# A change to a kernel

A Trainium2 kernel in raw Bass. Each change is traced through the code before it is run; then its result is given, and at the end why.

## The inputs

From the reference program:

~~~python
D_MODEL = 1024
BATCH = 1
SEQ = 512
DEPTH = 1
D_CONV = D_MODEL
CONV_WIDTH = 3
N_HEADS = 16
HEAD_DIM = 64
D_ATTN = N_HEADS * HEAD_DIM
ATTN_PATTERNS = ((128, 1), (512, 4), (2048, 16))
QB = 128
IN_COLS = 4 * D_CONV + 4 * D_ATTN + 2 * D_MODEL
EPS = 1e-6
NEG_INF = -1e30
FORCE_SCORE = 1e9
ROPE_THETA = 500000.0
Q_BLOCK = 128
A_HEADS = 8
A_KV_HEADS = 2
A_HEAD_DIM = 64
A_ROPE_DIM = A_HEAD_DIM // 4
CMP_LEN = 32
CMP_STRIDE = 16
CMP_HIDDEN = 256
SLC_LEN = 64
SLC_TOPK = 16
WINDOW = 512
A_WIDTH = A_HEADS * A_HEAD_DIM
A_KV_WIDTH = A_KV_HEADS * A_HEAD_DIM
B_HEADS = 8
Q_LORA = 256
KV_LORA = 128
B_NOPE = 64
B_ROPE = 32
B_V = 64
B_QK = B_NOPE + B_ROPE
B_WIDTH = B_HEADS * B_V
MIX_WIDTH = A_WIDTH + B_WIDTH
IN_SIZES = (A_WIDTH, A_KV_WIDTH, A_KV_WIDTH, A_KV_WIDTH, A_KV_WIDTH, A_KV_WIDTH, A_KV_WIDTH,
            3 * A_HEADS, Q_LORA, KV_LORA, B_ROPE)
IN_WIDTH = sum(IN_SIZES)
P_HEADS = 8
N_KEYS = 128
N_EXPERTS = N_KEYS * N_KEYS
P_KEY_DIM = 256
P_TOPK = 16
def setup_inputs(seed=0):
    out = dict(first_inputs(seed))
    for name, value in second_inputs(seed + 1).items():
        if name != "x":
            out[name + "_2"] = value
    return out
def setup_inputs(seed=0):
    import zlib
    import numpy as np
    out = dict(_drawn_inputs(seed))
    spreads = {}
    factors = {'norm_g': 3.433,
     'b_merge': 8.0,
     'norm1_gain_2': 3.031,
     'nsa_q_gain_2': 8.0,
     'nsa_kc_gain_2': 8.0,
     'nsa_ks_gain_2': 8.0,
     'nsa_kw_gain_2': 8.0,
     'mla_q_lora_gain_2': 5.789,
     'mla_kv_lora_gain_2': 5.125,
     'mla_q_gain_2': 6.065,
     'mla_k_gain_2': 5.643,
     'out_gain_a_2': 5.417,
     'out_gain_b_2': 5.332,
     'norm2_gain_2': 8.0,
     'peer_w_q_2': 5.375,
     'peer_sub_keys_2': 5.353,
     'peer_u_2': 5.925,
     'peer_v_2': 5.339}
    for name, (base, spread) in spreads.items():
        noise = np.random.default_rng([zlib.crc32(name.encode()), seed]).standard_normal(out[name].shape)
        drawn = base * np.exp(spread * noise) if base else spread * noise
        out[name] = __import__('jax').numpy.asarray(drawn.astype(out[name].dtype))
    for name, factor in factors.items():
        out[name] = (out[name] * factor).astype(out[name].dtype)
    return out
~~~

## The kernel

This version passes the check below. Parts that the changes do not touch are left out, as marked.

~~~python
from contextlib import ExitStack
import concourse.bass as bass
import numpy as np
from concourse import mybir
F32 = mybir.dt.float32
F32R = mybir.dt.float32r
I32 = mybir.dt.int32
U32 = mybir.dt.uint32
ALU = mybir.AluOpType
ACT = mybir.ActivationFunctionType
AX = mybir.AxisListType.X
P = 128
T = 512
TT = T // P
D = 1024
KC = D // P
EPS = 1e-6
NEG = -1e30
LOWEST = -3e38
# ... lines 20 to 26 left out
J_V = J_U + P
GROUPS = 16
GJ = 8
JOBS = J_V + GROUPS * GJ
# ... lines 31 to 34 left out
RING = 4
AHEAD = 2
LATE = 3
N_CMP = 31
CMP_LEN = 32
CMP_STRIDE = 16
QOFF = [0, 128, 384, 768]
# ... lines 42 to 47 stand in the diff
def _consts():
    parts, at = [], 0
# ... lines 50 to 62 left out
    for base in (0, 64):
# ... lines 64 to 77 left out
    for base in (0, 64):
# ... lines 79 to 93 left out
CONSTS = _consts()
# ... lines 95 to 105 left out
class Job:
    def __init__(self, m, i=0, per=RING):
        assert per % RING == 0
        self.n = i * per + m
        self.turn = i * (per // RING) + m // RING
        self.slot = m % RING
        self.parts = (m, i, per)
    def ahead(self, by=AHEAD):
        m, i, per = self.parts
        return Job(m + by, i, per)
def two_layer_kernel(nc, tiles, x_t, consts, gains, alibi, positions, cmp_w1, cmp_w2, w_uq, w_ukv,
                     sub_keys, gates_dram, acts_dram, out):
    ctx = ExitStack()
    with ctx:
        def sem(name):
# ... lines 121 to 127 stand in the diff
        raw = at("raw", 0, [P, RING, D])
        whi = at("whi", 16 * KB, [P, RING, D], F32R)
        wlo = at("wlo", 32 * KB, [P, RING, D], F32R)
        res = at("res", 48 * KB, [P, KC, T])
        act_hi = at("act_hi", 64 * KB, [P, KC, T], F32R)
        act_lo = at("act_lo", 80 * KB, [P, KC, T], F32R)
        place = 96 * KB
        con = at("con", place, [P, CONSTS.shape[1]])
        place = (place + CONSTS.shape[1] * 4 + 31) // 32 * 32
        gain = at("gain", place, [P, N_GAIN])
        place += N_GAIN * 4
        place = (place + 31) // 32 * 32
        def cols(name, n, dt=F32):
            nonlocal place
            t = at(name, place, [P, n], dt)
            place += (n * 4 + 31) // 32 * 32
            return t
        half_b = cols("half_b", 16)
# ... lines 146 to 157 stand in the diff
        prod = at("prod", place, [P, T + 2])
# ... lines 159 to 170 stand in the diff
        ya_lo = at("ya_lo", R + 48 * KB, [P, KC, T], F32R)
# ... lines 172 to 178 left out
        bias = at("bias", A0 + 26 * KB, [P, 2, T])
# ... lines 180 to 198 left out
        ksw = at("ksw", R + 44 * KB, [P, 2, T])
        vsw = at("vsw", R + 48 * KB, [P, 2, T])
        qh = at("qh", R + 52 * KB, [P, 4, T])
# ... lines 202 to 211 left out
        hid = at("hid", R + 72 * KB, [P, 4, 2 * N_CMP])
        hid_rows = at("hid_rows", R + 74 * KB, [P, 2, 256])
        vtb = at("vtb", R + 97.75 * KB, [P, 2, TT, P])
# ... lines 215 to 217 left out
        mv = at("mv", R + 10 * KB, [P, TT, T])
# ... lines 219 to 227 stand in the diff
        pq = at("pq", R + 32 * KB, [P, 16, T])
# ... lines 229 to 252 left out
        bank = [ctx.enter_context(nc.psum_tensor(f"bank{i}", [P, T], F32)) for i in range(8)]
        def k(name, rows=slice(0, P), cols=None):
            a, b = CONST[name]
            return con[rows, a:b] if cols is None else con[rows, a + cols.start:a + cols.stop]
# ... lines 257 to 259 left out
        ident, ones = k("ident"), k("ones")
# ... lines 261 to 280 left out
        stored = sem("stored")
        named = {}
        def S(name):
            if name not in named:
                named[name] = sem(name)
            return named[name]
# ... lines 287 to 290 left out
        def make_lo(dve, j):
            dve.wait_ge(hi_made, j.n + 1)
            dve.tensor_tensor(wlo[:, j.slot, :], raw[:, j.slot, :], whi[:, j.slot, :].bitcast(F32),
                              ALU.subtract).then_inc(lo_made, 1)
        def multiply(pe, j, hi, lo, before=None, chunks=range(KC)):
            if chunks[0] == 0:
                pe.wait_ge(lo_made, j.n + 1 + RING)
                pe.wait_ge(taken[j.slot], j.turn + 1)
# ... lines 299 to 310 left out
        def was_taken(eng, j):
# ... lines 312 to 386 stand in the diff
            if tt:
                pe.wait_ge(S("sel_copied"), tt)
            for n in range(3):
                last = turn(pe, bank[4][:, n * P:(n + 1) * P], sel[:, n, :, :].rearrange("p h k -> p (h k)"), ident)
# ... lines 391 to 393 left out
        def _(sp):
# ... lines 395 to 413 left out
        def _(pool):
# ... lines 415 to 485 left out
        def _(pe):
# ... lines 487 to 608 left out
            def rotate(r_, rows, w, x):
                if r_ >= 2:
                    pe.wait_ge(S("rot_used"), r_ - 1)
                pe.matmul(bank[4 + r_ % 2][rows, :], w, x, start=True, stop=True).then_inc(S("rot_made"), 1)
# ... lines 613 to 620 left out
            for kv in range(2):
                pe.wait_ge(S("hid_made"), kv + 1)
                for half in range(2):
                    last = turn(pe, bank[kv][:, 256 + 64 * half:256 + 64 * half + 2 * N_CMP],
                                        hid_rows[0:2 * N_CMP, kv, half * P:(half + 1) * P],
                                        k("ident", slice(0, 2 * N_CMP), slice(0, 2 * N_CMP)))
                last.then_inc(S("hid_turned"), 1)
# ... lines 628 to 641 stand in the diff
            row_unit(3, 6, high)
            pe.wait_ge(S("latents"), 3)
            row_unit(4, 2, low)
# ... lines 645 to 651 stand in the diff
            rotate(5, all_, k("rot64"), ksw[:, 1, :])
# ... lines 653 to 658 left out
            pe.matmul(bank[3][:, 320:320 + N_CMP], k("rot64"), kcr[:, :], start=True, stop=True).then_inc(S("kc_rot"), 1)
# ... lines 660 to 683 left out
            for p in range(20):
# ... lines 685 to 687 left out
                if 2 <= p < 10:
                    rotate(6 + p - 2, rot_rows, k("rot32", rot_rows), mq[rot_rows, p - 2, :])
                if p == 12:
                    pe.wait_ge(S("kr_scaled"), 1)
                    rotate(14, rot_rows, k("rot32", rot_rows), krg[rot_rows, :])
# ... lines 693 to 699 stand in the diff
                    pe.wait_ge(S("mk_normed"), h - 1)
# ... lines 701 to 714 stand in the diff
                    last.then_inc(sums_made, 1)
            pe.wait_ge(S("means_made"), 4)
# ... lines 717 to 727 stand in the diff
                multiply(pe, Job(J_E + m), act_hi, act_lo, chunk_normed(2 * KC), range(4, KC))
            for m in range(4, KC):
                multiply(pe, Job(J_E + m), act_hi, act_lo)
            for m, chunk in enumerate((0, 6, 7)):
                pe.wait_ge(*((S("sq_added"), 15) if m == 0 else (sq_made, 3 * KC + chunk + 1)))
# ... lines 733 to 794 left out
        def _(act):
# ... lines 796 to 818 left out
            def exps(c, e):
                act.wait_ge(negmax_made, c * 2 + e + 1)
                for qt in range(TT):
                    s = slice(QOFF[qt], QOFF[qt] + QW[qt])
                    act.activation(prob[:, e, s], prob[:, e, s], ACT.Exp, bias=negmax[:, 4 * e + qt:4 * e + qt + 1],
                                   accum_out=den[:, 4 * e + qt:4 * e + qt + 1]).then_inc(probs_exp, 1)
# ... lines 825 to 869 left out
            with act.Fori(0, 4) as i:
                def J(m):
                    return Job(J_B + m, i, 8)
                for h in range(2):
# ... lines 874 to 876 left out
                    act.activation(tg[:, 0, :], bank[0][:, :], ACT.Tanh, scale=0.5,
                                   bias=half_b[:, bass.ds(i * 2 + h, 1)]).then_inc(taken[0], 1)
# ... lines 879 to 881 left out
                    act.activation(tg[:, 1, :], bank[2][:, :], ACT.Tanh, scale=0.5,
                                   bias=half_b[:, bass.ds(i * 2 + h + 8, 1)]).then_inc(taken[2], 1)
                    act.wait_ge(merged, i * 2 + h + 1)
                    act.activation(mg_hi[:, bass.ds(i * 2 + h, 1), :], m1[:, :], ACT.Copy,
                                   scale=0.5).then_inc(mghi_made, 1)
# ... lines 887 to 898 left out
            def copy(dst, src, sm, scale=1.0):
                act.activation(dst, src, ACT.Copy, scale=scale).then_inc(sm, 1)
            def square(dst, src, sm):
                act.activation(dst, src, ACT.Square).then_inc(sm, 1)
            def rotary_tables():
# ... lines 904 to 907 left out
                for j in range(2):
                    act.wait_ge(S("rope_made"), 2 * j + 2)
                    act.activation(rope[:, 2 * j, :], angle_abs[:, j, :], ACT.Sin, scale=-1.0,
                                   bias=k("half_pi")).then_inc(S("rope_made"), 1)
            for m in range(14):
# ... lines 913 to 925 left out
                elif m == 3:
                    act.activation(krg[0:32, :], krg[0:32, :], ACT.Tanh, scale=0.5).then_inc(done, 1)
# ... lines 928 to 942 left out
            for kv in range(2):
                act.wait_ge(S("hid_turned"), kv + 1)
                copy(hid[:, 2 * kv:2 * kv + 2, :],
                     bank[kv][:, 256:384].rearrange("p (h n) -> p h n", h=2)[:, :, 0:2 * N_CMP], S("hid_copied"))
# ... lines 947 to 953 stand in the diff
# ... lines 954 to 963 left out
                else:
# ... lines 965 to 1022 stand in the diff
                copy(act_hi[:, c, :], o_a[:, c, :] if c < 4 else o_b[:, c - 4, :], hi_act)
# ... lines 1024 to 1038 left out
            def activation_of(j, turn):
                act.wait_ge(acts_stored[(j.slot - J_U) % RING], turn * 16 + 16)
# ... lines 1041 to 1111 left out
            def group(g2, slot, last=False):
# ... lines 1113 to 1119 left out
            with act.Fori(0, GROUPS // 2 - 1) as g2:
                group(g2, 0)
# ... lines 1122 to 1131 stand in the diff
            dve.sem_inc(scores_masked, 1)
# ... lines 1133 to 1140 left out
            def reciprocal_of(n, slot):
                dve.wait_ge(roots_made, n)
                dve.reciprocal(rrow[:, slot, :], rrow[:, slot, :]).then_inc(S("newton"), 1)
# ... lines 1144 to 1170 left out
            def mask_scores(c, e):
# ... lines 1172 to 1174 left out
                for qt in range(TT):
                    b, col = QBANK[qt]
                    dve.tensor_tensor_reduce(out=prob[:, e, QOFF[qt]:QOFF[qt] + QW[qt]],
# ... lines 1178 to 1180 left out
                                             accum_out=mx[:, 4 * e + qt:4 * e + qt + 1]).then_inc(scores_masked, 1)
# ... lines 1182 to 1331 left out
            for m in range(1, 14):
# ... lines 1333 to 1339 left out
                if m == 7:
                    dve.wait_ge(S("rope_made"), 6)
                    dve.wait_ge(S("shifted"), 32)
                    for kv in range(2):
                        for grp in range(2):
# ... lines 1345 to 1348 left out
                            pos = gain[:, at0:at0 + CMP_LEN // 2].unsqueeze(2).broadcast_to((P, CMP_LEN // 2, N_CMP))
# ... lines 1350 to 1355 stand in the diff
            dve.wait_ge(ssq_made, 1)
            def by_tile(t, a, b):
                return t.rearrange("p (t n) -> p t n", t=TT)[:, :, a:b]
            for a, b, width in ((0, 12, 64), (12, 13, 256), (13, 14, 128)):
                dve.tensor_scalar(by_tile(ms[:, 0:64], a, b), by_tile(bank[7][:, 0:64], a, b), 1.0 / width, EPS,
                                  ALU.mult, ALU.add).then_inc(ms_made, 1)
# ... lines 1362 to 1408 left out
                dve.tensor_scalar(diag[0:N_CMP, grp, 0:N_CMP], k("ident", slice(0, N_CMP), slice(0, N_CMP)),
                                  rstd[0:N_CMP, grp:grp + 1], None, ALU.mult).then_inc(diag_made, 1)
# ... lines 1411 to 1420 left out
            dve.tensor_tensor(kc_tmp[:, :], bank[3][:, 320:320 + N_CMP], at_ends(1), ALU.mult).then_inc(S("kc_step"), 1)
            dve.tensor_tensor(kcr[:, :], kcr[:, :], at_ends(0), ALU.mult).then_inc(S("kc_step"), 1)
            dve.wait_ge(S("kc_step"), 2)
            dve.tensor_tensor(kcr[:, :], kcr[:, :], kc_tmp[:, :], ALU.add).then_inc(S("kc_roped"), 1)
            r96 = slice(64, 96)
            for h in range(8):
                if h == 7:
                    dve.wait_ge(S("mla_sums_made"), 8)
                    dve.tensor_scalar(by_tile(ms[:, 0:64], 0, 8), by_tile(bank[6][:, 128:192], 0, 8), 1.0 / 96, EPS,
                                      ALU.mult, ALU.add).then_inc(ms_made, 1)
# ... lines 1431 to 1433 left out
            dve.tensor_scalar(krg[r96, :], krg[r96, :], g("mk", 0, r96), None, ALU.mult).then_inc(S("kr_scaled"), 1)
            dve.wait_ge(S("kr_scaled"), 1)
            apply_rope(14, krg[r96, :], r96, 1)
            dve.wait_ge(S("mla_sums_made"), 16)
# ... lines 1438 to 1471 stand in the diff
            dve.wait_ge(S("kr_spread"), 1)
            for h in range(9):
                if h < 8:
                    diag_unit(6 + h, 8 + h)
                if h:
                    dve.wait_ge(row_made, 7 + h)
# ... lines 1478 to 1530 stand in the diff
                make_act_lo(o_a[:, c, :], 2 * KC, c)
            invert(5, 1)
            split_activations(lambda kc: (o_b[:, kc - 4, :], o_b[:, kc - 4, :]), "out", 1, 2 * KC, 4, 4)
            for m in range(8):
                j = Job(J_E + m)
                result_of(dve, j)
                dve.tensor_tensor(res[:, m, :], res[:, m, :], bank[j.slot][:, :], ALU.add).then_inc(taken[j.slot], 1)
# ... lines 1538 to 1557 left out
            step = S("route_step")
# ... lines 1559 to 1704 left out
    part = {n: w_in[8 * j:8 * j + 8] for j, n in enumerate("xc bg cg zc q k v za gc ga".split())}
# ... lines 1706 to 1709 left out
    cut = np.cumsum([0, 512, 128, 128, 128, 128, 128, 128, 24, 256, 128, 32])
    q, kc, vc, ks, vs, kw, vw, gt, cq, ckv, kr = (w2[:, cut[j]:cut[j + 1]] for j in range(11))
    order = [h for c in range(4) for h in (c, c + 4)]
    qh = q.reshape(D, 8, 64)[:, order].reshape(D, 512)
# ... lines 1714 to 1772 left out
~~~

## The check

Each version is built for the chip and then run in the instruction-level simulator with its race detector on. The run must end, and the outputs must be finite and agree with the reference within bounds. A version can fail by a data race, a semaphore race, a deadlock, NaN or inf, wrong values, a read of memory that it has not written, or a refusal by the build. The simulator fills memory that was never written with NaN and refuses most reads of bytes that still belong to an earlier tile. The race detector takes semaphore waits and drains, with what follows from them, as order. Queue order serves between TensorE's matmuls and transposes, except in the row-tile case below; on another engine it does not order a compute instruction's write after an earlier compute instruction's read, whatever the distance. It also counts as data races, when nothing orders them, two engines on one PSUM bank and 32-partition quadrant, reads included; two matmuls from different row tiles of one tiling mode into one bank and quadrant; and two Pool instructions in which different Q7 cores both read or both write the same 16 partitions, the cores being counted from each operand's start partition. A wait on an engine's compute instruction covers its earlier compute instructions. Most reads of SBUF or PSUM bytes last written under another tensor's name are refused, padding included.

## Change 1, to the kernel above

~~~diff
--- before.py
+++ after.py
@@ -42,6 +42,9 @@
 QW = [128, 256, 384, 512]
 QALL = 1280
 QBANK = [(0, 0), (0, 128), (1, 0), (2, 0)]
+PAIR_STEPS = [[(0, 0), (1, 128)], [(2, 0)], [(3, 0)]]
+PAIR_AT = [(0, 384), (384, 384), (768, 512)]
+MASKED = [4, 6, 8]
 SCALE_A = 64.0 ** -0.5
 SCALE_B = 96.0 ** -0.5
 CONST = {}
@@ -121,7 +124,7 @@
             return ctx.enter_context(nc.semaphore(name))
         KB = 1024
         base = nc.sbuf_base if isinstance(nc.sbuf_base, int) else 0
-        base = (base + 63) // 64 * 64
+        base = (base + 255) // 256 * 256
         def at(name, place, shape, dt=F32):
             return nc.alloc_sbuf_tensor_at(name, shape, dt, offset=base + int(place))
         ROW = 2 * KB
@@ -146,12 +149,12 @@
         neg_half = cols("neg_half", 64)
         ms = cols("ms", 64)
         rstd = cols("rstd", 64)
-        mx = cols("mx", 24)
+        mx = cols("mx", 32)
         negmax = cols("negmax", 24)
         waited = cols("waited", 2)
-        den = cols("den", 24)
-        inv = cols("inv", 24)
-        factor = cols("factor", 24)
+        den = cols("den", 32)
+        inv = cols("inv", 32)
+        factor = cols("factor", 32)
         rq_a = cols("rq_a", 32)
         rq_b = cols("rq_b", 32)
         gate = cols("gate", TT * 24)
@@ -159,12 +162,12 @@
         m1 = at("m1", place, [P, T])
         cprob = cols("cprob", 2 * P)
         kcr = cols("kcr", N_CMP)
-        kc_sq = cols("kc_sq", N_CMP)
-        kc_tmp = cols("kc_tmp", N_CMP)
+        kc_sq = cprob[:, 0:N_CMP]
+        kc_tmp = cprob[:, 32:32 + N_CMP]
         vcs = cols("vcs", P)
         w2s = at("w2s", place, [P, 2, 2, 64])
         place += 1024
-        R = (place + 31) // 32 * 32
+        R = (place + 63) // 64 * 64
         yc_hi = at("yc_hi", R, [P, KC, T], F32R)
         yc_lo = at("yc_lo", R + 16 * KB, [P, KC, T], F32R)
         ya_hi = at("ya_hi", R + 32 * KB, [P, KC, T], F32R)
@@ -219,9 +222,11 @@
         sqb = at("sqb", R + 18 * KB, [P, 2, T])
         mq = at("mq", 64 * KB, [P, 8, T])
         mk = at("mk", 80 * KB, [P, 8, T])
-        prob3 = at("prob3", R + 18 * KB, [P, 3, QALL])
-        probT2 = at("probT2", R + 60 * KB, [P, 2, TT, T])
+        pair_prob = [[at(f"pair_prob{n}_{e}", R + a * KB, [P, QALL]) for e, a in enumerate(places)]
+                     for n, places in enumerate([(18, 23), (28, 60), (65, 70), (0, 5)])]
         cprobT = at("cprobT", R + 76 * KB, [P, T])
+        cmp_prob = cprob[:, :].rearrange("p (t e n) -> p t e n", t=TT, e=2)
+        cmp_real = cmp_prob[:, :, :, 0:N_CMP]
         o_a = at("o_a", R + 33 * KB, [P, 4, T])
         o_b = at("o_b", R + 90 * KB, [P, 4, T])
         sqo = at("sqo", R + 78 * KB, [P, 4, T])
@@ -312,75 +317,77 @@
             eng.wait_ge(taken[j.slot], j.turn + 2)
         def turn(pe, out, x, unit):
             return pe.transpose(out, x, unit)
-        PASSES = []
+        half = [slice(0, 64), slice(64, P)]
+        PAIRS = []
         for c in range(4):
-            for grp in range(2):
-                rows = slice(64 * grp, 64 * grp + 64)
-                for b in range(2):
-                    PASSES.append(dict(
-                        q=qh[rows, c, :], k=ksw[rows, b, :], v=[vtb[:, b, kb, rows] for kb in range(TT)],
-                        rows=rows, rq=(rq_a, 2 * c + grp), gate=(c + 4 * grp, 1 + b), first=(b == 0), last=False,
-                        head=2 * c + grp if b else None, chunk=c, group=grp, opens=(b == 0 and grp == 0),
-                        closes=(b == 1 and grp == 1)))
-        for h in range(8):
-            rows = slice(64 * (h % 2), 64 * (h % 2) + 64)
-            PASSES.append(dict(
-                q=mq[0:96, h, :], k=mk[0:96, h, :], v=[mv[:, kb, 64 * h:64 * h + 64] for kb in range(TT)],
-                rows=rows, rq=(rq_b, h), gate=None, first=True, last=True, head=None, chunk=4 + h // 2,
-                opens=(h % 2 == 0), closes=(h % 2 == 1)))
-        def rq_col(x, tt):
-            t, h = x["rq"]
-            return t[:, tt * 8 + h:tt * 8 + h + 1]
-        def pass_scores(pe, p):
-            x = PASSES[p]
-            if p:
-                pe.wait_ge(S("p_masked"), 4 * p)
-                heads = sum(y["head"] is not None for y in PASSES[:p])
-                if heads:
-                    pe.wait_ge(S("c_masked"), 4 * heads)
+            for b in range(2):
+                PAIRS.append(dict(
+                    q=[qh[half[e], c, :] for e in range(2)], k=[ksw[half[e], b, :] for e in range(2)],
+                    v=[[vtb[:, b, kb, half[e]] for kb in range(TT)] for e in range(2)],
+                    rq=(rq_a, 2 * c), gate=3 * c + 1 + b, first=(b == 0), last=False, cmp=c if b else None,
+                    chunk=c, closes=(b == 1)))
+        for j in range(4):
+            PAIRS.append(dict(
+                q=[mq[0:96, 2 * j + e, :] for e in range(2)], k=[mk[0:96, 2 * j + e, :] for e in range(2)],
+                v=[[mv[:, kb, 64 * (2 * j + e):64 * (2 * j + e) + 64] for kb in range(TT)] for e in range(2)],
+                rq=(rq_b, 2 * j), gate=None, first=True, last=True, cmp=None, chunk=4 + j, closes=True))
+        def score_bank(i, step, e):
+            return bank[2 * ((3 * i + step) % 2) + e]
+        def pair_col(i, e, qt):
+            return 8 * (i % 3) + 2 * qt + e
+        def pair_scores(pe, i, step):
+            x = PAIRS[i]
+            before = 3 * i + step - 2
+            if before >= 0:
+                pe.wait_ge(S("p_masked"), 8 * (before // 3) + MASKED[before % 3])
+                y = PAIRS[before // 3]
+                if y["cmp"] is not None and before % 3 == 0:
+                    pe.wait_ge(S("c_scaled_in"), 2 * y["cmp"] + 2)
+            for qt, col in PAIR_STEPS[step]:
+                for e in range(2):
+                    last = pe.matmul(score_bank(i, step, e)[:, col:col + QW[qt]], x["q"][e][:, qt * P:(qt + 1) * P],
+                                     x["k"][e][:, 0:QW[qt]], start=True, stop=True)
+            if step == 0 and x["cmp"] is not None:
+                for qt in range(TT):
+                    for e in range(2):
+                        last = pe.matmul(score_bank(i, step, e)[:, 384 + 32 * qt:384 + 32 * qt + N_CMP],
+                                         x["q"][e][:, qt * P:(qt + 1) * P], kcr[half[e], :], start=True, stop=True)
+            last.then_inc(S("p_scores"), 1)
+        def pair_turn(pe, i, e):
+            pe.wait_ge(S("p_scaled"), 8 * i + 4 * e + 4)
+            for step in range(3):
+                t = 6 * i + 3 * e + step
+                if t >= 2:
+                    pe.wait_ge(S("p_copied"), t - 1)
+                for qt, col in PAIR_STEPS[step]:
+                    for kb in range(qt + 1):
+                        last = turn(pe, bank[4 + t % 2][:, col + kb * P:col + (kb + 1) * P],
+                                    pair_prob[i % 4][e][:, QOFF[qt] + kb * P:QOFF[qt] + (kb + 1) * P], ident)
+                last.then_inc(S("p_turned"), 1)
+        def cmp_turn(pe, c):
+            pe.wait_ge(S("c_scaled"), c + 1)
+            if c:
+                pe.wait_ge(S("c_copied"), c)
             for qt in range(TT):
-                b, col = QBANK[qt]
-                pe.matmul(bank[b][:, col:col + QW[qt]], x["q"][:, qt * P:(qt + 1) * P], x["k"][:, 0:QW[qt]],
-                          start=True, stop=True).then_inc(S("p_scores"), 1)
-            if x["head"] is not None:
-                for qt in range(TT):
-                    last = pe.matmul(bank[0][:, 384 + 32 * qt:384 + 32 * qt + N_CMP],
-                                     x["q"][:, qt * P:(qt + 1) * P], kcr[x["rows"], :], start=True, stop=True)
-                last.then_inc(S("c_scores"), 1)
-        def pass_turn(pe, p):
-            x = PASSES[p]
-            pe.wait_ge(S("p_scaled"), 4 * p + 4)
-            if p:
-                pe.wait_ge(S("p_copied"), 4 * p)
+                last = turn(pe, bank[7][0:64, qt * P:(qt + 1) * P], cprob[:, 64 * qt:64 * qt + 64], ident)
+            last.then_inc(S("c_turned"), 1)
+        def pair_mix(pe, i):
+            x = PAIRS[i]
+            pe.wait_ge(S("p_copied"), 6 * i + 6)
+            if x["first"] and x["chunk"]:
+                pe.wait_ge(S("o_taken"), x["chunk"])
             for qt in range(TT):
-                b, col = QBANK[qt]
                 for kb in range(qt + 1):
-                    last = turn(pe, bank[3 + b][:, col + kb * P:col + (kb + 1) * P],
-                                        prob3[:, p % 3, QOFF[qt] + kb * P:QOFF[qt] + (kb + 1) * P], ident)
-                last.then_inc(S("p_turned"), 1)
-            if x["head"] is not None:
-                h = x["head"]
-                pe.wait_ge(S("c_scaled"), 4 * h + 4)
-                if h:
-                    pe.wait_ge(S("c_copied"), h)
-                for qt in range(TT):
-                    last = turn(pe, bank[7][0:N_CMP, qt * P:(qt + 1) * P],
-                                        cprob[:, P * (h % 2) + 32 * qt:P * (h % 2) + 32 * qt + N_CMP], ident)
-                last.then_inc(S("c_turned"), 1)
-        def pass_mix(pe, p):
-            x = PASSES[p]
-            rows = x["rows"]
-            pe.wait_ge(S("p_copied"), 4 * p + 4)
-            if x["opens"] and x["chunk"]:
-                pe.wait_ge(S("o_taken"), x["chunk"])
-            for kb in range(TT):
-                last = pe.matmul(bank[6][rows, kb * P:T], x["v"][kb], probT2[:, p % 2, kb, kb * P:T],
-                                 start=(x["first"] and kb == 0), stop=(x["last"] and kb == TT - 1))
-            if x["head"] is not None:
-                pe.wait_ge(S("c_copied"), x["head"] + 1)
-                grp = x["group"]
-                last = pe.matmul(bank[6][rows, :], vcs[0:N_CMP, 64 * grp:64 * grp + 64], cprobT[0:N_CMP, :],
-                                 start=False, stop=True)
+                    at_ = QOFF[qt] + kb * P
+                    for e in range(2):
+                        last = pe.matmul(bank[6][half[e], qt * P:(qt + 1) * P], x["v"][e][kb],
+                                         pair_prob[i % 4][e][:, at_:at_ + P],
+                                         start=(x["first"] and kb == 0), stop=(x["last"] and kb == qt))
+            if x["cmp"] is not None:
+                pe.wait_ge(S("c_copied"), x["cmp"] + 1)
+                for e in range(2):
+                    rows = slice(32 * e, 32 * e + N_CMP)
+                    last = pe.matmul(bank[6][half[e], :], vcs[rows, half[e]], cprobT[rows, :], start=False, stop=True)
             last.then_inc(S("p_mixed"), 1)
         def turn_selection(pe, tt):
             pe.wait_ge(S("selected"), tt + 1)
@@ -628,14 +635,14 @@
             pe.wait_ge(S("hid_copied"), 2)
             pe.wait_ge(S("w2_landed"), 16)
             for grp in range(2):
-                for half in range(2):
-                    pe.matmul(bank[3][64 * grp:64 * grp + 64, 0:N_CMP], w2s[:, 0, half, :],
-                              hid[:, half, grp * N_CMP:(grp + 1) * N_CMP], start=(half == 0), stop=(half == 1))
+                for part in range(2):
+                    pe.matmul(bank[3][64 * grp:64 * grp + 64, 0:N_CMP], w2s[:, 0, part, :],
+                              hid[:, part, grp * N_CMP:(grp + 1) * N_CMP], start=(part == 0), stop=(part == 1))
             for grp in range(2):
-                for half in range(2):
-                    last = pe.matmul(bank[3][0:N_CMP, 64 + 64 * grp:128 + 64 * grp],
-                                     hid[:, 2 + half, grp * N_CMP:(grp + 1) * N_CMP], w2s[:, 1, half, :],
-                                     start=(half == 0), stop=(half == 1))
+                for part in range(2):
+                    last = pe.matmul(bank[3][32 * grp:32 * grp + N_CMP, 64 + 64 * grp:128 + 64 * grp],
+                                     hid[:, 2 + part, grp * N_CMP:(grp + 1) * N_CMP], w2s[:, 1, part, :],
+                                     start=(part == 0), stop=(part == 1))
             last.then_inc(S("kc_made"), 1)
             pe.wait_ge(S("latents"), 2)
             row_unit(2, 6, low)
@@ -645,7 +652,7 @@
             row_unit(5, 2, high)
             for c in range(2, 4):
                 rotate(c, all_, k("rot64"), qh[:, c, :])
-            pe.wait_ge(S("kc_copied"), 3)
+            pe.wait_ge(S("kc_copied"), 4)
             pe.matmul(bank[7][0:N_CMP, 96:98], kc_sq[:, :], halves, start=True, stop=True).then_inc(ssq_made, 1)
             pe.wait_ge(S("kw_normed"), 2)
             rotate(4, all_, k("rot64"), ksw[:, 0, :])
@@ -693,7 +700,8 @@
             pe.wait_ge(S("roped"), 6)
             pe.wait_ge(S("kc_roped"), 1)
             pe.wait_ge(S("prod_taken"), 20)
-            pass_scores(pe, 0)
+            for step in range(3):
+                pair_scores(pe, 0, step)
             pe.wait_ge(S("rot_used"), 15)
             for h in range(8):
                 if h >= 2:
@@ -701,14 +709,21 @@
                 row_unit(6 + h, 4 + h % 2, slice(0, 96))
             pe.wait_ge(S("roped"), 15)
             pe.wait_ge(S("mk_normed"), 8)
-            pass_scores(pe, 1)
-            for p in range(len(PASSES)):
-                if p + 2 < len(PASSES):
-                    pass_scores(pe, p + 2)
-                pass_turn(pe, p)
-                if p:
-                    pass_mix(pe, p - 1)
-                if p == 18:
+            for step in range(3):
+                pair_scores(pe, 1, step)
+            for i in range(len(PAIRS)):
+                if i + 2 < len(PAIRS):
+                    pair_scores(pe, i + 2, 0)
+                    pair_scores(pe, i + 2, 1)
+                pair_turn(pe, i, 0)
+                if i + 2 < len(PAIRS):
+                    pair_scores(pe, i + 2, 2)
+                pair_turn(pe, i, 1)
+                if PAIRS[i]["cmp"] is not None:
+                    cmp_turn(pe, PAIRS[i]["cmp"])
+                if i:
+                    pair_mix(pe, i - 1)
+                if i == 9:
                     pe.wait_ge(S("o_squared"), 4)
                     for c in range(4):
                         last = add_squares(7, sqo[:, c, :], c == 0, c == 3)
@@ -717,11 +732,11 @@
             for c in range(3):
                 pe.wait_ge(S("o_squared"), 5 + c)
                 add_squares(7, sqo[:, c, :], c == 0)
-            pe.wait_ge(S("p_masked"), 4 * len(PASSES))
+            pe.wait_ge(S("p_masked"), 8 * len(PAIRS))
             for m in range(4):
                 multiply(pe, Job(J_E + m), act_hi, act_lo, chunk_normed(2 * KC), range(4))
                 if m == 0:
-                    pass_mix(pe, len(PASSES) - 1)
+                    pair_mix(pe, len(PAIRS) - 1)
                     pe.wait_ge(S("o_squared"), 8)
                     add_squares(7, sqo[:, 3, :], last=True).then_inc(sums_made, 1)
             for m in range(4):
@@ -947,7 +962,9 @@
             act.wait_ge(S("kc_made"), 1)
             copy(kcr[:, :], bank[3][:, 0:N_CMP], S("kc_copied"))
             square(kc_sq[:, :], bank[3][:, 0:N_CMP], S("kc_copied"))
-            copy(vcs[0:N_CMP, :], bank[3][0:N_CMP, 64:192], S("kc_copied"))
+            for grp in range(2):
+                rows = slice(32 * grp, 32 * grp + N_CMP)
+                copy(vcs[rows, 64 * grp:64 * grp + 64], bank[3][rows, 64 + 64 * grp:128 + 64 * grp], S("kc_copied"))
             for p in range(20):
                 act.wait_ge(S("prod_made"), p + 1)
                 b = bank[p % 2]
@@ -965,58 +982,56 @@
                     copy(mv[:, p - 16, :], b[:, :], S("prod_taken"))
             act.wait_ge(S("roped"), 15)
             copy(mk[64:96, :, :], krg[64:96, :].unsqueeze(1).broadcast_to((32, 8, T)), S("kr_spread"))
-            def pass_exp(p):
-                x, s3 = PASSES[p], 4 * (p % 3)
-                act.wait_ge(S("p_negmax"), p + 1)
+            def pair_exp(i, e):
+                if e == 0:
+                    act.wait_ge(S("p_negmax"), i + 1)
                 for qt in range(TT):
                     s = slice(QOFF[qt], QOFF[qt] + QW[qt])
-                    act.activation(prob3[:, p % 3, s], prob3[:, p % 3, s], ACT.Exp,
-                                   bias=negmax[:, s3 + qt:s3 + qt + 1],
-                                   accum_out=den[:, s3 + qt:s3 + qt + 1]).then_inc(S("p_exp"), 1)
-                if x["head"] is not None:
-                    h = x["head"]
-                    act.wait_ge(S("c_negmax"), h + 1)
-                    c0 = 16 + 4 * (h % 2)
-                    for qt in range(TT):
-                        s = slice(P * (h % 2) + 32 * qt, P * (h % 2) + 32 * qt + N_CMP)
-                        act.activation(cprob[:, s], cprob[:, s], ACT.Exp, bias=negmax[:, c0 + qt:c0 + qt + 1],
-                                       accum_out=den[:, c0 + qt:c0 + qt + 1]).then_inc(S("c_exp"), 1)
-            def pass_copy(p):
-                x = PASSES[p]
-                act.wait_ge(S("p_turned"), 4 * p + 2)
-                copy(probT2[:, p % 2, 0, 0:256], bank[3][:, 0:256], S("p_copied"))
-                copy(probT2[:, p % 2, 1, P:2 * P], bank[3][:, 256:384], S("p_copied"))
-                for qt in (2, 3):
-                    act.wait_ge(S("p_turned"), 4 * p + qt + 1)
-                    copy(probT2[:, p % 2, 0:qt + 1, qt * P:(qt + 1) * P],
-                         bank[2 + qt][:, 0:QW[qt]].rearrange("p (k q) -> p k q", q=P), S("p_copied"))
-                if x["head"] is not None:
-                    act.wait_ge(S("c_turned"), x["head"] + 1)
-                    if x["head"]:
-                        act.wait_ge(S("p_mixed"), p - 1)
-                    copy(cprobT[0:N_CMP, :], bank[7][0:N_CMP, :], S("c_copied"))
-            def pass_out(p):
-                x = PASSES[p]
+                    n = pair_col(i, e, qt)
+                    act.activation(pair_prob[i % 4][e][:, s], pair_prob[i % 4][e][:, s], ACT.Exp,
+                                   bias=negmax[:, n:n + 1], accum_out=den[:, n:n + 1]).then_inc(S("p_exp"), 1)
+            def cmp_exp(c):
+                act.wait_ge(S("c_shifted"), c + 1)
+                act.activation(cmp_real, cmp_real, ACT.Exp).then_inc(S("c_exp"), 1)
+            def pair_copy(i, e):
+                for step in range(3):
+                    t = 6 * i + 3 * e + step
+                    a, n = PAIR_AT[step]
+                    act.wait_ge(S("p_turned"), t + 1)
+                    copy(pair_prob[i % 4][e][:, a:a + n], bank[4 + t % 2][:, 0:n], S("p_copied"))
+            def cmp_copy(c):
+                act.wait_ge(S("c_turned"), c + 1)
+                if c:
+                    act.wait_ge(S("p_mixed"), 2 * c)
+                copy(cprobT[0:64, :], bank[7][0:64, :], S("c_copied"))
+            def pair_out(i):
+                x = PAIRS[i]
                 if x["closes"]:
-                    act.wait_ge(S("p_mixed"), p + 1)
+                    act.wait_ge(S("p_mixed"), i + 1)
                     c = x["chunk"]
                     if c == 4:
                         act.wait_ge(sums_made, 4)
                     square(sqo[:, c % 4, :], bank[6][:, :], S("o_squared"))
                     copy(o_a[:, c, :] if c < 4 else o_b[:, c - 4, :], bank[6][:, :], S("o_taken"))
-            pass_exp(0)
-            for p in range(len(PASSES)):
-                if p + 1 < len(PASSES):
-                    pass_exp(p + 1)
-                if p >= 2:
-                    pass_out(p - 2)
-                pass_copy(p)
-                if p == 19:
+            pair_exp(0, 0)
+            pair_exp(0, 1)
+            for i in range(len(PAIRS)):
+                for e in range(2):
+                    if i + 1 < len(PAIRS):
+                        pair_exp(i + 1, e)
+                        if e and PAIRS[i + 1]["cmp"] is not None:
+                            cmp_exp(PAIRS[i + 1]["cmp"])
+                    pair_copy(i, e)
+                if PAIRS[i]["cmp"] is not None:
+                    cmp_copy(PAIRS[i]["cmp"])
+                if i:
+                    pair_out(i - 1)
+                if i == 9:
                     root(4, 0, 7, 512)
             for c in range(4):
                 act.wait_ge(normed, 2 * KC + c + 1)
                 copy(act_hi[:, c, :], o_a[:, c, :], hi_act)
-            pass_out(len(PASSES) - 1)
+            pair_out(len(PAIRS) - 1)
             root(5, 1, 7, 512)
             for c in range(4, 8):
                 act.wait_ge(normed, 2 * KC + c + 1)
@@ -1122,10 +1137,10 @@
                 group(g2, 1)
             group(GROUPS // 2 - 1, 0)
             group(GROUPS // 2 - 1, 1, last=True)
-            for slot in range(RING):
-                was_taken(act, Job(JOBS - RING + slot))
-            act.dma_start(out, res[:, :, :]).then_inc(stored, 16)
-            act.wait_ge(stored, 16)
+            for dc in range(KC):
+                was_taken(act, Job(JOBS - KC + dc))
+                act.dma_start(out[:, dc, :], res[:, dc, :]).then_inc(stored, 16)
+            act.wait_ge(stored, 16 * KC)
         @block.vector
         def _(dve):
             dve.sem_inc(lo_made, RING)
@@ -1350,6 +1365,7 @@
                             dve.tensor_tensor(kp[:, kv, :, grp * N_CMP:(grp + 1) * N_CMP], src, pos, ALU.add)\
                                 .then_inc(S("kp_made"), 1)
             dve.wait_ge(S("gates_turned"), 1)
+            dve.memset(cmp_prob[:, :, :, N_CMP:32], 0.0).then_inc(S("c_padded"), 1)
             dve.tensor_scalar(gate[:, :], bank[6][:, 0:TT * 24], 0.5, 0.5, ALU.mult, ALU.add).then_inc(S("gates_made"), 1)
             for m in (12, 13):
                 make_lo(dve, Job(J_D + m).ahead(RING))
@@ -1438,34 +1454,67 @@
             dve.tensor_scalar(by_tile(ms[:, 0:64], 8, 16), by_tile(bank[7][:, 128:192], 8, 16), 1.0 / 96, EPS,
                               ALU.mult, ALU.add).then_inc(ms_made, 1)
             causal, cmask = k("causal"), k("cmp_mask")
-            def pass_mask(p):
-                x, s3 = PASSES[p], 4 * (p % 3)
-                for qt in range(TT):
-                    b, col = QBANK[qt]
-                    dve.wait_ge(S("p_scores"), 4 * p + max(qt + 1, 2))
-                    if qt == 0 and x["head"] is not None:
-                        dve.wait_ge(S("c_scores"), x["head"] + 1)
-                    dve.tensor_tensor_reduce(out=prob3[:, p % 3, QOFF[qt]:QOFF[qt] + QW[qt]],
-                                             in0=bank[b][:, col:col + QW[qt]], in1=causal[:, T - QW[qt]:T],
-                                             scale=rq_col(x, qt), scalar=LOWEST, op0=ALU.add, op1=ALU.max,
-                                             accum_out=mx[:, s3 + qt:s3 + qt + 1]).then_inc(S("p_masked"), 1)
-                if x["head"] is not None:
-                    h = x["head"]
-                    c0 = 16 + 4 * (h % 2)
-                    for qt in range(TT):
-                        dve.tensor_tensor_reduce(out=cprob[:, P * (h % 2) + 32 * qt:P * (h % 2) + 32 * qt + N_CMP],
-                                                 in0=bank[0][:, 384 + 32 * qt:384 + 32 * qt + N_CMP],
-                                                 in1=cmask[:, N_CMP * qt:N_CMP * (qt + 1)], scale=rq_col(x, qt),
-                                                 scalar=LOWEST, op0=ALU.add, op1=ALU.max,
-                                                 accum_out=mx[:, c0 + qt:c0 + qt + 1]).then_inc(S("c_masked"), 1)
-                dve.wait_ge(S("p_masked"), 4 * p + 4)
-                dve.tensor_scalar(negmax[:, s3:s3 + 4], mx[:, s3:s3 + 4], -1.0, None, ALU.mult).then_inc(S("p_negmax"), 1)
-                if x["head"] is not None:
-                    dve.wait_ge(S("c_masked"), 4 * h + 4)
-                    dve.tensor_scalar(negmax[:, c0:c0 + 4], mx[:, c0:c0 + 4], -1.0, None, ALU.mult)\
-                        .then_inc(S("c_negmax"), 1)
+            def pair_mask(i, step):
+                x = PAIRS[i]
+                rq, h = x["rq"]
+                dve.wait_ge(S("p_scores"), 3 * i + step + 1)
+                if step == 0 and i >= 4:
+                    dve.wait_ge(S("p_mixed"), i - 3)
+                for e in range(2):
+                    for qt, col in PAIR_STEPS[step]:
+                        n = pair_col(i, e, qt)
+                        dve.tensor_tensor_reduce(out=pair_prob[i % 4][e][:, QOFF[qt]:QOFF[qt] + QW[qt]],
+                                                 in0=score_bank(i, step, e)[:, col:col + QW[qt]],
+                                                 in1=causal[:, T - QW[qt]:T],
+                                                 scale=rq[:, qt * 8 + h + e:qt * 8 + h + e + 1], scalar=LOWEST,
+                                                 op0=ALU.add, op1=ALU.max,
+                                                 accum_out=mx[:, n:n + 1]).then_inc(S("p_masked"), 1)
+                if step == 0 and x["cmp"] is not None:
+                    c = x["cmp"]
+                    if c:
+                        dve.wait_ge(S("c_turned"), c)
+                    for e in range(2):
+                        by = rq[:, :].rearrange("p (t h) -> p t h", t=TT)[:, :, h + e:h + e + 1]
+                        dve.tensor_tensor(cmp_real[:, :, e, :],
+                                          score_bank(i, step, e)[:, 384:512]
+                                          .rearrange("p (t n) -> p t n", t=TT)[:, :, 0:N_CMP],
+                                          by.broadcast_to((P, TT, N_CMP)), ALU.mult).then_inc(S("c_scaled_in"), 1)
+                if step == 2:
+                    a = pair_col(i, 0, 0)
+                    dve.wait_ge(S("p_masked"), 8 * i + 8)
+                    dve.tensor_scalar(negmax[:, a:a + 8], mx[:, a:a + 8], -1.0, None, ALU.mult)\
+                        .then_inc(S("p_negmax"), 1)
+                    if x["cmp"] is not None:
+                        cmp_mask(x["cmp"])
+            def by_head(t, a=24):
+                return t[:, a:a + 8].rearrange("p (t e) -> p t e", t=TT)
+            def cmp_mask(c):
+                n = 3 * c
+                dve.wait_ge(S("c_scaled_in"), 2 * c + 2)
+                dve.tensor_tensor(cmp_real, cmp_real, cmask.rearrange("p (t n) -> p t n", t=TT).unsqueeze(2)
+                                  .broadcast_to((P, TT, 2, N_CMP)), ALU.add).then_inc(S("c_masked"), 1)
+                dve.wait_ge(S("c_masked"), 2 * c + 1)
+                dve.tensor_reduce(by_head(mx), cmp_real, AX, ALU.max).then_inc(S("c_masked"), 1)
+                dve.wait_ge(S("c_masked"), 2 * c + 2)
+                dve.tensor_tensor(cmp_real, cmp_real, by_head(mx).unsqueeze(3).broadcast_to((P, TT, 2, N_CMP)),
+                                  ALU.subtract).then_inc(S("c_shifted"), 1)
+            def cmp_scale(c):
+                step = S("c_step")
+                dve.wait_ge(S("c_exp"), c + 1)
+                dve.tensor_reduce(by_head(den), cmp_real, AX, ALU.add).then_inc(step, 1)
+                dve.wait_ge(step, 4 * c + 1)
+                dve.reciprocal(inv[:, 24:32], den[:, 24:32]).then_inc(step, 1)
+                dve.wait_ge(step, 4 * c + 2)
+                dve.tensor_tensor(by_head(factor), by_head(inv), gates_of(3 * c), ALU.mult).then_inc(step, 1)
+                dve.wait_ge(step, 4 * c + 3)
+                dve.tensor_scalar(factor[:, 24:26], factor[:, 24:26], k("valid"), None, ALU.mult).then_inc(step, 1)
+                dve.wait_ge(step, 4 * c + 4)
+                dve.tensor_tensor(cmp_real, cmp_real, by_head(factor).unsqueeze(3).broadcast_to((P, TT, 2, N_CMP)),
+                                  ALU.mult).then_inc(S("c_scaled"), 1)
             dve.wait_ge(S("rq_made"), 1)
-            pass_mask(0)
+            dve.wait_ge(S("c_padded"), 1)
+            for step in range(3):
+                pair_mask(0, step)
             dve.wait_ge(rstd_made, 4)
             dve.tensor_scalar(by_tile(rq_b[:, :], 0, 8), by_tile(rstd[:, 0:64], 0, 8), SCALE_B, None,
                               ALU.mult).then_inc(S("rq_made"), 1)
@@ -1478,53 +1527,40 @@
                     dve.tensor_tensor(mk[0:96, h - 1, :], mk[0:96, h - 1, :], bank[4 + (h - 1) % 2][0:96, :], ALU.mult)\
                         .then_inc(S("mk_normed"), 1)
             dve.wait_ge(S("rq_made"), 2)
-            def gates_of(h, branch):
-                return gate[:, :].rearrange("p (t n) -> p t n", t=TT)[:, :, 3 * h + branch:3 * h + branch + 1]\
-                    .rearrange("p t n -> p (t n)")
-            def pass_scale(p):
-                x, s3 = PASSES[p], 4 * (p % 3)
-                dve.wait_ge(S("p_exp"), 4 * p + 4)
-                dve.reciprocal(inv[:, s3:s3 + 4], den[:, s3:s3 + 4]).then_inc(S("p_inv"), 1)
+            def gates_of(n):
+                return gate[:, :].rearrange("p (t e n) -> p t e n", t=TT, e=2)[:, :, :, n:n + 1]\
+                    .rearrange("p t e n -> p t (e n)")
+            def pair_scale(i):
+                x, a = PAIRS[i], pair_col(i, 0, 0)
+                dve.wait_ge(S("p_exp"), 8 * i + 8)
+                dve.reciprocal(inv[:, a:a + 8], den[:, a:a + 8]).then_inc(S("p_inv"), 1)
                 by = inv
-                if x["gate"]:
-                    dve.wait_ge(S("p_inv"), p + 1)
-                    dve.tensor_tensor(factor[:, s3:s3 + 4], inv[:, s3:s3 + 4], gates_of(*x["gate"]), ALU.mult)\
+                dve.wait_ge(S("p_inv"), i + 1)
+                if x["gate"] is not None:
+                    dve.tensor_tensor(by_head(factor, a), by_head(inv, a), gates_of(x["gate"]), ALU.mult)\
                         .then_inc(S("p_factor"), 1)
-                    dve.wait_ge(S("p_factor"), p + 1)
+                    dve.wait_ge(S("p_factor"), i + 1)
                     by = factor
-                else:
-                    dve.wait_ge(S("p_inv"), p + 1)
-                for qt in range(TT):
-                    s = slice(QOFF[qt], QOFF[qt] + QW[qt])
-                    dve.tensor_scalar(prob3[:, p % 3, s], prob3[:, p % 3, s], by[:, s3 + qt:s3 + qt + 1], None,
-                                      ALU.mult).then_inc(S("p_scaled"), 1)
-                if x["head"] is not None:
-                    h = x["head"]
-                    c0 = 16 + 4 * (h % 2)
-                    dve.wait_ge(S("c_exp"), 4 * h + 4)
-                    dve.reciprocal(inv[:, c0:c0 + 4], den[:, c0:c0 + 4]).then_inc(S("c_step"), 1)
-                    dve.wait_ge(S("c_step"), 3 * h + 1)
-                    dve.tensor_tensor(factor[:, c0:c0 + 4], inv[:, c0:c0 + 4], gates_of(x["gate"][0], 0), ALU.mult)\
-                        .then_inc(S("c_step"), 1)
-                    dve.wait_ge(S("c_step"), 3 * h + 2)
-                    dve.tensor_tensor(factor[:, c0:c0 + 1], factor[:, c0:c0 + 1], k("valid"), ALU.mult)\
-                        .then_inc(S("c_step"), 1)
-                    dve.wait_ge(S("c_step"), 3 * h + 3)
+                for e in range(2):
                     for qt in range(TT):
-                        s = slice(P * (h % 2) + 32 * qt, P * (h % 2) + 32 * qt + N_CMP)
-                        dve.tensor_scalar(cprob[:, s], cprob[:, s], factor[:, c0 + qt:c0 + qt + 1], None, ALU.mult)\
-                            .then_inc(S("c_scaled"), 1)
-            pass_mask(1)
-            for p in range(len(PASSES)):
-                pass_scale(p)
-                if p + 2 < len(PASSES):
-                    pass_mask(p + 2)
-                if p == 20:
+                        s = slice(QOFF[qt], QOFF[qt] + QW[qt])
+                        n = pair_col(i, e, qt)
+                        dve.tensor_scalar(pair_prob[i % 4][e][:, s], pair_prob[i % 4][e][:, s], by[:, n:n + 1], None,
+                                          ALU.mult).then_inc(S("p_scaled"), 1)
+                if x["cmp"] is not None:
+                    cmp_scale(x["cmp"])
+            for step in range(3):
+                pair_mask(1, step)
+            for i in range(len(PAIRS)):
+                pair_scale(i)
+                if i + 2 < len(PAIRS):
+                    for step in range(3):
+                        pair_mask(i + 2, step)
+                if i == 10:
                     reciprocal_of(4, 0)
-                if p == 21:
                     improve(4, 0)
-                if p >= 22:
-                    for c in (2 * p - 44, 2 * p - 43):
+                if i == 11:
+                    for c in range(4):
                         dve.scalar_tensor_tensor(out=o_a[:, c, :], in0=o_a[:, c, :], scalar=g("out", c),
                                                  in1=rrow[:, 0, :], op0=ALU.mult, op1=ALU.mult).then_inc(normed, 1)
             for c in range(4):
~~~

### Trace

1. The hunks, in order.
   - Constants `PAIR_STEPS`, `PAIR_AT`, `MASKED`.
   - `base` is rounded to 256.
   - `mx`, `den`, `inv`, `factor` grow to 32 columns.
   - `kc_sq`, `kc_tmp` become slices of `cprob`; `R` is rounded to 64.
   - `prob3`, `probT2` become eight `pair_prob` tensors; views `cmp_prob`, `cmp_real`.
   - TensorE helpers: scores in banks 0-3, transposes in 4-5 and 7, mix in 6.
   - The loop variable `half` becomes `part`; the second head group's rows go to 32..62 of bank 3.
   - `kc_copied` is waited at 4; PE loop by pairs.
   - ScalarE: split `vcs` copy, pair exps, copies and outs.
   - Output stored in eight DMAs.
   - VectorE: padding memset, `pair_mask`, `cmp_mask`, `cmp_scale`, `pair_scale`, new loop.

2. Space. `pair_prob` tensors are 1280*4 = 5 KiB each: R+18..23, 23..28, 28..33, 60..65, 65..70, 70..75, 0..5, 5..10. `mv` starts at R+10, `o_a` is R+33..41, `cprobT` R+76..78, `sqo` R+78..86. No printed tensor that is live in the loop overlaps them. Early owners of R+0..10 and R+23..28 are in lines left out, so the order of the first `pair_mask(0, ...)` write to 23..28 after them cannot be settled here.

3. `cprob` aliasing. `kc_sq` is columns 0..30 and `kc_tmp` 32..62, both under the name `cprob`. The memset writes columns 31, 63, 95 and so on, disjoint from both. Could `cmp_real` overwrite `kc_tmp` too early? The first such write follows `p_scores`, which PE issues after `pe.wait_ge(S("kc_roped"), 1)`; that closes it. The padding read by `cmp_turn` is ordered by `dve.wait_ge(S("c_padded"), 1)` and `c_scaled`.

4. `kc_copied`: kcr, kc_sq and two vcs copies give 4, which agrees with the wait. `vcs[32e:32e+31, half[e]]` is exactly what the two copies write, from bank 3 rows 0..30 and 32..62 at columns 64..127 and 128..191. The transpose of `cprob[:, 64qt:64qt+64]` puts e=0 on rows 0..30 and e=1 on rows 32..62. Layout closes.

5. Name `half`: the remaining `for half in range(2)` in the hidden-row code is local to the PE function, while `pair_scores` reads the kernel-level list. No clash in printed code.

6. Score banks. With s = 3i+step, banks are 2*(s%2)+e. s=0 uses 0,1; s=1 uses 2,3; s=2 uses 0,1 after `p_masked` >= 4. For s=5 (pair 1, step 2), before=3, the waits are `p_masked` >= 12 and `c_scaled_in` >= 2. Step 0 makes four masks per pair and two scale instructions, so both are met. For s=35, before=33: 8*11+4 = 92, met by `pair_mask(11, 0)`. The two row tiles e=0 and e=1 use different banks, so the row-tile collision does not arise.

7. Turn banks. t = 6i+3e+step, bank 4+t%2, waiting `p_copied` >= t-1, that is, copy t-2 done. t=2 waits 1, t=71 waits 70. The in-place copy back waits `p_turned` >= t+1, after the transpose has read. Columns: step 0 has qt 0 at 0 and qt 1 at 128, copied as (0, 384). They agree with `QOFF`.

8. Deadlock? PE at i=0 issues scores(2,0) and (2,1), needing `p_masked` 14 and 16, both from `pair_mask(1)`. turn(0,0) then needs `p_scaled` 4 from `pair_scale(0)`; scores(2,2) needs 20, from `pair_mask(2, 0)`. VectorE at i=2 reaches `pair_mask(4, 0)` and waits `p_mixed` >= 1, which PE gives at i=1. ScalarE at i=2 waits `p_mixed` >= 2 for `pair_out(1)`, given by PE at i=2; mix(2) at i=3 then waits `o_taken` >= 1. At i=9, `pair_out(8)` waits `sums_made` 4, issued by PE after mix(8), which needs `o_squared` 4, already made by i=8. No cycle.

9. Small statistics. Columns 8*(i%3)+2qt+e fill 0..23, the compressed ones 24..31. `c_step` gets four per c and its waits are 4c+1..4c+4. `gates_of(3c+1+b)` selects 12e+3c+b, which is head c+4e. `mx`, `inv` and `factor` reuse is separated by waits through `p_exp`, `c_exp` and `c_turned`. This closes.

10. Now the accumulation in bank 6. The old loop put `kb` outermost: `bank[6][rows, kb * P:T]` with `start=(x["first"] and kb == 0)`. Its single start covered all 512 columns. The new loop is
    `for qt in range(TT): for kb in range(qt + 1):` with output `bank[6][half[e], qt * P:(qt + 1) * P]` and `start=(x["first"] and kb == 0)`.
    So there are now four starts per half, each 128 columns wide. Does a start disturb the other columns' state? The Trainium skill's PSUM page states that a matmul with the first flag clears the written bits, not the data, of the whole 2 KiB bank in the quadrants it writes; a later matmul without it overwrites where the bit is clear.

11. Pair 0 (c=0, b=0, first=True), rows 0..63. qt=0 starts and sets bits on columns 0..127. qt=1, kb=0 starts: all bits of the bank in those two quadrants are cleared, then 128..255 are set; kb=1 adds there. qt=2 clears again and sets 256..383. qt=3 clears again and sets 384..511. Data in all columns is right, but only columns 384..511 keep the bit. Rows 64..127 (e=1) are other quadrants and end the same way.

12. Does anything set the bits again or end the sum before the next use? Pair 0 has closes=False, so `pair_out(0)` copies nothing. `pair_mix(pe, 1)` has first=False, so start is False throughout.
    - qt=0, kb=0 on columns 0..127: bit clear, so pair 0's sum is overwritten.
    - qt=1, kb=0 on 128..255: overwritten; kb=1 adds to the new value only.
    - qt=2: the same.
    - qt=3: bit set, so it adds properly.

    The compressed matmul over all 512 columns then finds all bits set and adds. Queries 0..383 thus lose the whole b=0 branch. The same occurs for pairs 2/3, 4/5, 6/7, hence all four chunks of `o_a`.

13. Do the MLA pairs 8..11 suffer? Each has first and last in one pair; every qt group is complete before the next start, and cleared bits leave the data. They are right. The fault is confined to the gated two-branch pairs.

14. Does it show as another class? The overwritten values are finite and written, queue order holds on PE, and the skill says such a lost group raises no error on the chip. One of three gated branches missing on three quarters of the rows, before `out` normalisation, changes `o_a` by a large fraction; it reaches the residual and the output.

15. Output DMAs: `was_taken(act, Job(JOBS - KC + dc))` then chunk dc is stored; the total is 16*8, matching the wait. Whether chunk dc is final at that job lies in lines left out.

16. Ranking. The lost partial sums in bank 6 follow from printed lines on every schedule. The early write to R+23..28 is only an unsettled possibility. The forecast is finite but wrong values.

Verdict before the run: it gives wrong values (chance of passing: 6 in 100).

### Result

The version deadlocked.

~~~text
DeadlockException: Deadlock detected!
simulate(): machine quiescent with 38 timeline(s) still parked — deadlock:
  core 0 I-13044: parked on SemWait { wait: SyncWait { sync_type: semaphore, id: 110, ant_name: Some("lo_made"), wait_mode: sem_ge_reg, wait_value: None, wait_reg: Some("SP_tmp_192") }, receive_overhead_ns: 0 }
  core 0 I-2116: parked on SemWait { wait: SyncWait { sync_type: semaphore, id: 202, ant_name: Some("c_scaled_in"), wait_mode: sem_ge_imm, wait_value: Some(4), wait_reg: None }, receive_overhead_ns: 29 }
  core 0 I-417: parked on SemWait { wait: SyncWait { sync_type: semaphore, id: 118, ant_name: Some("sq_made"), wait_mode: sem_ge_imm, wait_value: Some(26), wait_reg: None }, receive_overhead_ns: 35 }
  core 0 I-6603: parked on SemWait { wait: SyncWait { sync_type: semaphore, id: 204, ant_name: Some("p_turned"), wait_mode: sem_ge_imm, wait_value: Some(10), wait_reg: None }, receive_overhead_ns: 8 }
[cut]
~~~

## Trying a fix

TensorE's `c_scaled_in` wait at 4 matches `pair_scores(pe, 3, 2)`: before is 9, y is pair 3, cmp 1. Only `pair_mask(3, 0)` supplies increments 3 and 4, after `dve.wait_ge(S("c_turned"), 1)`. That count comes from `cmp_turn(pe, 0)`, which the new PE loop at i=1 queues behind those scores and `pair_turn(pe, 1, 1)`. ScalarE's `p_turned` 10 is that turn, t=9. The `lo_made` and `sq_made` waits likely follow; the message is cut. The repair queues `cmp_turn` before step 2's scores; dropping the `c_turned` wait would let `cprob` be overwritten unread. The same move mends pairs 5 and 7. Steps 10 to 12 separately found that bank 6 restarts per qt, so that line gets one start and one stop per half.

~~~diff
--- before.py
+++ after.py
@@ -383,5 +383,6 @@
                         last = pe.matmul(bank[6][half[e], qt * P:(qt + 1) * P], x["v"][e][kb],
                                          pair_prob[i % 4][e][:, at_:at_ + P],
-                                         start=(x["first"] and kb == 0), stop=(x["last"] and kb == qt))
+                                         start=(x["first"] and qt == 0 and kb == 0),
+                                         stop=(x["last"] and qt == TT - 1 and kb == qt))
             if x["cmp"] is not None:
                 pe.wait_ge(S("c_copied"), x["cmp"] + 1)
@@ -717,9 +718,9 @@
                     pair_scores(pe, i + 2, 1)
                 pair_turn(pe, i, 0)
-                if i + 2 < len(PAIRS):
-                    pair_scores(pe, i + 2, 2)
                 pair_turn(pe, i, 1)
                 if PAIRS[i]["cmp"] is not None:
                     cmp_turn(pe, PAIRS[i]["cmp"])
+                if i + 2 < len(PAIRS):
+                    pair_scores(pe, i + 2, 2)
                 if i:
                     pair_mix(pe, i - 1)
~~~

At i=1 both turns and `cmp_turn` need only `pair_scale(1)` and ScalarE copies, so `c_turned` reaches 1 before the scores wait for `pair_mask(3, 0)`. Scores for step 2 still precede TensorE's next iteration, and all counts stay the same. With one start per half, later qt blocks overwrite on clear bits and the second branch adds. What remains is a race the deadlock hid, such as the earlier write at R+23 KB, or a value error behind left-out lines. Chance of passing: 72 in 100.

The patched version passed the check.

The pass confirms that the wait cycle is gone and that the two edits together give accepted values; it was not run on a chip. No run tested the start and stop edit alone. The patch cures the cycle, but the step 2 scores of pairs 2 to 11 now also queue behind `pair_turn(pe, i, 1)`, which breaking the cycle did not require. Moving `cmp_turn` up, right after `pair_turn(pe, i, 0)`, would break the cycle and leave those scores ahead of `pair_turn(pe, i, 1)`.

## Why change 1 failed

Each queue waits in program order: an instruction that releases a wait cannot stand behind one that depends on what the wait holds back. The rule comes from the code. Before the change `cprob` had two halves by `h % 2`, and `pass_mask` waited on no `c_turned`. A chip would hang too: the Trainium skill's page on debugging hangs names unsatisfiable semaphore waits as a cause.

The trace in hindsight. Step 8 went wrong. It tested i=0, then jumped to i=2, and closed with "No cycle." The trip i=1 is the first where the scores ahead belong to a second compressed pair. Step 6 checked `c_scaled_in` only for pair 1, where c=0 skips the `c_turned` wait in `pair_mask`, and did not check it for pairs 3, 5 and 7.

Steps 14 and 16 then forecast wrong values as met first; the run stopped before any output. The lost sums of steps 10 to 12 were not run to a result, but follow from the Trainium skill's PSUM page on what the start flag clears. The patched version does not have that fault: its start needs `qt == 0 and kb == 0`, so only the first matmul of a chunk in each half clears the bank's bits. Step 9 slips by one without effect on its conclusion: `gates_of(3c+1+b)` selects column 12e+3c+1+b, which is branch 1+b of head c+4e.

To carry over. When a new wait guards the reuse of a buffer, as where a double buffer becomes a single one, trace the first trip on which that wait is active, and check that the instruction releasing it is issued before any same-queue wait that depends on the buffer's next fill.
